# A change to a kernel

A Trainium2 kernel in raw Bass. Each change is traced through the code before it is run; then its result is given, and at the end why.

## The inputs

From the reference program:

~~~python
D_MODEL = 2048
BATCH = 1
SEQ = 256
DEPTH = 2
DEC_BATCH = 8
DEC_SEQ = 8
PAST_LEN = 2048
PAGE_SIZE = 128
N_MIXERS = 2
N_CONV_LAYERS = (DEPTH + 1) // 2
N_MLSTM_LAYERS = DEPTH // 2
CONV_WIDTH = 31
CONV_STATE = CONV_WIDTH - 1
N_HEADS = 8
DV_HEAD = D_MODEL // N_HEADS
DQK_HEAD = DV_HEAD // 2
CHUNK = 64
D_FF = -(-8 * D_MODEL // (3 * 256)) * 256
RMS_EPS = 1e-6
LN_EPS = 1e-5
kernel_name = 'hybrid_conformer_conv_mlstm_decoder_step'
_drawn_inputs = setup_inputs
def setup_inputs(seed: int = 0) -> dict:
    key = jax.random.key(seed)
    ks = iter(jax.random.split(key, 40))
    def nrm(shape, scale):
        return scale * jax.random.normal(next(ks), shape, jnp.float32)
    D = D_MODEL
    NC, NM = N_CONV_LAYERS, N_MLSTM_LAYERS
    HK = N_HEADS * DQK_HEAD
    HV = N_HEADS * DV_HEAD
    return {
        'x_prompt': nrm((BATCH, SEQ, D), 1.0),
        'x_sample': nrm((DEC_BATCH, DEC_SEQ, D), 1.0),
        'cache_conv': nrm((NC, DEC_BATCH, CONV_STATE, D), 0.5),
        'state_C': nrm((NM, DEC_BATCH, N_HEADS, DQK_HEAD, DV_HEAD), 0.3),
        'state_n': nrm((NM, DEC_BATCH, N_HEADS, DQK_HEAD), 0.3),
        'state_m': nrm((NM, DEC_BATCH, N_HEADS), 0.5),
        'conv_w_pw1': nrm((NC, D, 2 * D), D ** -0.5),
        'conv_b_pw1': nrm((NC, 2 * D), 0.02),
        'conv_w_dw': nrm((NC, CONV_WIDTH, D), CONV_WIDTH ** -0.5),
        'conv_b_dw': nrm((NC, D), 0.02),
        'conv_ln_g': 1.0 + nrm((NC, D), 0.05),
        'conv_ln_b': nrm((NC, D), 0.02),
        'conv_w_pw2': nrm((NC, D, D), D ** -0.5),
        'conv_b_pw2': nrm((NC, D), 0.02),
        'mlstm_w_q': nrm((NM, D, HK), D ** -0.5),
        'mlstm_w_k': nrm((NM, D, HK), D ** -0.5),
        'mlstm_w_v': nrm((NM, D, HV), D ** -0.5),
        'mlstm_w_o': nrm((NM, D, HV), D ** -0.5),
        'mlstm_w_i': nrm((NM, D, N_HEADS), D ** -0.5),
        'mlstm_b_i': -3.0 + nrm((NM, N_HEADS), 0.1),
        'mlstm_w_f': nrm((NM, D, N_HEADS), D ** -0.5),
        'mlstm_b_f': 3.0 + nrm((NM, N_HEADS), 0.1),
        'mlstm_g_norm': 1.0 + nrm((NM, HV), 0.05),
        'mlstm_w_out': nrm((NM, HV, D), HV ** -0.5),
        'ffn_w_gate': nrm((DEPTH, D, D_FF), D ** -0.5),
        'ffn_w_up': nrm((DEPTH, D, D_FF), D ** -0.5),
        'ffn_w_down': nrm((DEPTH, D_FF, D), D_FF ** -0.5),
        'norm_mix_pre': 1.0 + nrm((DEPTH, D), 0.05),
        'norm_mix_post': 1.0 + nrm((DEPTH, D), 0.05),
        'norm_ffn_pre': 1.0 + nrm((DEPTH, D), 0.05),
        'norm_ffn_post': 1.0 + nrm((DEPTH, D), 0.05),
    }
def setup_inputs(seed=0):
    import zlib
    import numpy as np
    out = dict(_drawn_inputs(seed))
    spreads = {}
    factors = {}
    for name, (base, spread) in spreads.items():
        noise = np.random.default_rng([zlib.crc32(name.encode()), seed]).standard_normal(out[name].shape)
        drawn = base * np.exp(spread * noise) if base else spread * noise
        out[name] = __import__('jax').numpy.asarray(drawn.astype(out[name].dtype))
    for name, factor in factors.items():
        out[name] = (out[name] * factor).astype(out[name].dtype)
    return out
~~~

## The kernel

This version passes the check below. Parts that the changes do not touch are left out, as marked.

~~~python
from contextlib import ExitStack
import concourse.bass as bass
from concourse import mybir
ALU = mybir.AluOpType
ACT = mybir.ActivationFunctionType
F32 = mybir.dt.float32
F32R = mybir.dt.float32r
P = 128
BIG = -1.0e30
AHEAD = 3
SLOTS = 4
BANKS = 4
# ... lines 13 to 28 left out
def trunk_kernel(
    nc: bass.Bass,
    x_prompt: bass.AP, x_sample: bass.AP, cache_conv: bass.AP, state_C: bass.AP, state_n: bass.AP,
    state_m: bass.AP, conv_w_pw1: bass.AP, conv_b_pw1: bass.AP, conv_w_dw: bass.AP,
    conv_b_dw: bass.AP, conv_ln_g: bass.AP, conv_ln_b: bass.AP, conv_w_pw2: bass.AP,
    conv_b_pw2: bass.AP, mlstm_w_q: bass.AP, mlstm_w_k: bass.AP, mlstm_w_v: bass.AP,
    mlstm_w_o: bass.AP, mlstm_w_i: bass.AP, mlstm_b_i: bass.AP, mlstm_w_f: bass.AP,
    mlstm_b_f: bass.AP, mlstm_g_norm: bass.AP, mlstm_w_out: bass.AP, ffn_w_gate: bass.AP,
    ffn_w_up: bass.AP, ffn_w_down: bass.AP, norm_mix_pre: bass.AP, norm_mix_post: bass.AP,
    norm_ffn_pre: bass.AP, norm_ffn_post: bass.AP,
    y_prompt: bass.AP, y_sample: bass.AP, conv_prompt: bass.AP, conv_sample: bass.AP,
    C_prompt: bass.AP, n_prompt: bass.AP, m_prompt: bass.AP,
    C_sample: bass.AP, n_sample: bass.AP, m_sample: bass.AP,
):
    _, TP, D = x_prompt.shape
    B, L, _ = x_sample.shape
    TS = B * L
    T = TP + TS
    C = D // P
    _, _, H, DK, DV = state_C.shape
# ... lines 49 to 71 left out
    with ctx:
        def sem(name):
            return ctx.enter_context(nc.semaphore(name))
        at = [(nc.sbuf_base + 63) // 64 * 64]
        def sb(name, shape, dt=F32, place=None):
            size = 4
            for n in shape[1:]:
                size *= n
            where = at[0] if place is None else place[0]
            nxt = (where + size + 31) // 32 * 32
            if place is None:
                at[0] = nxt
            else:
                place[0] = nxt
            return nc.alloc_sbuf_tensor_at(name, list(shape), dt, offset=where)
# ... lines 87 to 90 left out
        xg = sb("xg", [P, C, T], place=[at[0] - 2 * C * T * 4])
        assert at[0] % 32 == 0 and (C * T * 4) % 32 == 0
        branch_at = [at[0]]
# ... lines 94 to 99 left out
        diags_a = sb("diags_a", [P, 16, P], place=[hi_at + SLOTS * 1024 * 2])
        diags_b = sb("diags_b", [P, 16, P], place=[lo_at + SLOTS * 1024 * 2])
# ... lines 102 to 108 left out
        ident = sb("ident", [P, P])
        ones = sb("ones", [P, P])
        fold = sb("fold", [P, TS])
        eps = sb("eps", [P, 2])
        rx = sb("rx", [P, T])
        rp = sb("rp", [P, T])
        root = sb("root", [P, T])
# ... lines 116 to 119 left out
        acc2 = sb("acc2", [P, 2, T], place=[at[0] - 2 * T * 4])
# ... lines 121 to 127 left out
        mask_p = sb("mask_p", [P, TP])
        mask_s = sb("mask_s", [TS, TS])
# ... lines 130 to 132 left out
        u_smp = sb("u_smp", [P, C, B, TAIL + L], place=here)
        u_rows_at = here[0]
        cache_rows = sb("cache_rows", [B // 2 * TAIL, 2, D], place=here)
        u_spare = [u_rows_at]
        u_rows = sb("u_rows", [TS + TAIL, D], place=u_spare)
        u_new = sb("u_new", [P, C, TS + TAIL], place=u_spare)
        assert u_spare[0] <= here[0]
        u_prm_at = here[0]
        u_prm = sb("u_prm", [P, C, TAIL + TP], place=here)
        x_rows2 = sb("x_rows2", [TS, D], place=[u_prm_at])
        assert here[0] <= shared_end
        x_rows = sb("x_rows", [P, 2, D], place=[branch_at[0]])
        wdw_rows = sb("wdw_rows", [P, 4, P], place=here)
        assert here[0] <= shared_end
        spare = [xl_at]
        pair = lambda name, *shape: sb(name, [P, *shape], place=spare)
        WIN, LANES, WSLOTS = TAIL + L, TP // L + B, 3
# ... lines 150 to 155 stand in the diff
        qT = cell("qT", [P, T])
        kT = cell("kT", [P, T])
        vT = cell("vT", [P, 2, T])
        v_tok = cell("v_tok", [P, 3, DV + 1])
        kw = cell("kw", [P, 3, DK])
        kw_seq = cell("kw_seq", [TS, B, DK])
# ... lines 162 to 168 stand in the diff
        qn = cell("qn", [P, TS])
        g_state = cell("g_state", [P, B])
        hq = cell("hq", [P, 2, T])
        Cn_prm = cell("Cn_prm", [P, DV + B + 1])
        c_tok = cell("c_tok", [P, 3, H])
        gr_tok = cell("gr_tok", [P, 3, H])
        tC = cell("tC", [P, 2, T])
        n0T = cell("n0T", [P, B * H])
        n_new = cell("n_new", [P, B * H + H])
        assert here[0] <= shared_end, (here[0], shared_end)
        here = [shared_at]
        row = lambda name, n=T: sb(name, [H, n], place=here)
# ... lines 181 to 183 left out
        m_row = sb("m_row", [H, T], place=[tB_at])
        assert here[0] <= shared_at + C * T * 4
        here = [shared_at]
        y_rows = sb("y_rows", [P, 3, D], place=here)
        PS = ctx.enter_context(nc.psum_tensor("PS", [P, 8, 512], F32))
# ... lines 189 to 203 left out
        def vec(name, c, n=1):
            return vcol[:, bass.ds(c + v_at[name], n)]
        raw_in = [sem(f"raw_in{s}") for s in range(SLOTS)]
        hi_done, lo_done, units_used = sem("hi_done"), sem("lo_done"), sem("units_used")
        bank_done = sem("bank_done")
        banks_read = sem("banks_read")
        x_in = [sem("x_in0"), sem("x_in1")]
        vec_in, wdw_in, cache_in, gates_in, C0_in = (sem(n) for n in ("vec_in", "wdw_in", "cache_in", "gates_in", "C0_in"))
        consts_ready, vec_turned, vec_ready = sem("consts_ready"), sem("vec_turned"), sem("vec_ready")
        x_even = sem("x_even")
        x_turned, cache_turned, cache_ready = sem("x_turned"), sem("cache_turned"), sem("cache_ready")
        prep_scaled, prep_front, prep_act = sem("prep_scaled"), sem("prep_front"), sem("prep_act")
        prep_sq, prep_hi, prep_lo, prep_sum = sem("prep_sq"), sem("prep_hi"), sem("prep_lo"), sem("prep_sum")
        pair_sum = sem("pair_sum")
        stat_sum, stat_root, stat_inv, ln_step = sem("stat_sum"), sem("stat_root"), sem("stat_inv"), sem("ln_step")
        sums_clear = sem("sums_clear")
        br_out, br_sq, br_acc = sem("br_out"), sem("br_sq"), sem("br_acc")
        up_gate, up_silu, up_prod, up_hi, h_ready = (sem(n) for n in ("up_gate", "up_silu", "up_prod", "up_hi", "h_ready"))
        glu_in, glu_sig, u_laid, conv_step, conv_sq, conv_sum = (
            sem(n) for n in ("glu_in", "glu_sig", "u_laid", "conv_step", "conv_sq", "conv_sum"))
        diag_ready, tail_u, tail_mm, tail_step, tail_out = (
            sem(n) for n in ("diag_ready", "tail_u", "tail_mm", "tail_step", "tail_out"))
        mean_sum, mean_sq = sem("mean_sum"), sem("mean_sq")
        u_packed, u_turned, u_copied, u_out = sem("u_packed"), sem("u_turned"), sem("u_copied"), sem("u_out")
        gate_mm, row_dve, row_act, row_turned, row_cols, n0_turned = (
# ... lines 229 to 235 stand in the diff
        inter_done, inter_ready = sem("inter_done"), sem("inter_ready")
        hq_ready, hq_sq, hq_sum, hq_ln, hq_rs, hn_ready = (
            sem(n) for n in ("hq_ready", "hq_sq", "hq_sum", "hq_ln", "hq_rs", "hn_ready"))
        Cp_done, Cp_read, Cs_done, C_new, n_scaled, n_done = (
            sem(n) for n in ("Cp_done", "Cp_read", "Cs_done", "C_new", "n_scaled", "n_done"))
        o_gate = sem("o_gate")
        C_out, Cp_out, m_out, n_turned, n_copied, y_turned, y_copied, y_out, stored = (
            sem(n) for n in ("C_out", "Cp_out", "m_out", "n_turned", "n_copied", "y_turned", "y_copied", "y_out", "stored"))
        CACHE_TURNS = {2: [0], 3: [1], 4: [2, 3], 5: [4], 6: [5, 6], 7: [7]}
# ... lines 245 to 260 left out
        def tail_weights(j, slot):
            quads = raw[:, slot, :, :].rearrange("p k (r n) -> p (k r) n", r=2)
            w = conv_w_pw1[0].rearrange("(k p) n -> p k n", p=P)[:, 4 * (j % 4):4 * (j % 4) + 4, :]
            col = (C - 2 + j // 4) * P
            yield quads[:, :, 0:P], w[:, :, col:col + P]
            yield quads[:, :, P:2 * P], w[:, :, D + col:D + col + P]
# ... lines 267 to 270 left out
        def weight_dmas(p, g, j, slot):
# ... lines 272 to 274 left out
            if p.name == "pw1":
                w = rows2(conv_w_pw1[0], 2 * j)
                yield raw[:, slot, :, 0:half], w[:, :, bass.ds(g * half, half)]
                yield raw[:, slot, :, half:2 * half], w[:, :, bass.ds(g * half + D, half)]
            elif p.name[:2] == "up":
                l, s0 = int(p.name[2]), seg_of[p.name[3]] * P
                yield raw[:, slot, :, 0:half], rows2(ffn_w_gate[l], 2 * j)[:, :, bass.ds(g * half + s0, half)]
                yield raw[:, slot, :, half:2 * half], rows2(ffn_w_up[l], 2 * j)[:, :, bass.ds(g * half + s0, half)]
            elif p.name == "qkv":
                yield raw[:, slot, :, 0:P], rows2(mlstm_w_q[0], 2 * j)[:, :, bass.ds(g * P, P)]
                yield raw[:, slot, :, P:2 * P], rows2(mlstm_w_k[0], 2 * j)[:, :, bass.ds(g * P, P)]
                yield raw[:, slot, :, 2 * P:4 * P], rows2(mlstm_w_v[0], 2 * j)[:, :, bass.ds(g * DV, DV)]
            else:
                w, first = {"pw2": (conv_w_pw2[0], 0), "o": (mlstm_w_o[0], 0), "out": (mlstm_w_out[0], 0)}.get(
                    p.name) or (ffn_w_down[int(p.name[4])], seg_of[p.name[5]])
                w = rows2(w, first + 2 * j)[:, :, bass.ds(g * 512, 512)]
# ... lines 291 to 298 left out
        def _(sp):
# ... lines 300 to 313 left out
            for p in phases:
# ... lines 315 to 320 left out
                with sp.Fori(first, p.groups // per - (p.name == "pw1")) as it:
# ... lines 322 to 335 left out
        def _(pool):
            g = nc.gpsimd
            g.memset(ident[:, :], 0.0).then_inc(consts_ready, 1)
            pool.wait_ge(consts_ready, 1)
            g.affine_select(out=ident[:, :], in_=ident[:, :], compare_op=ALU.not_equal, fill=1.0, base=0,
                            pattern=[[-1, P]], channel_multiplier=1).then_inc(consts_ready, 1)
            g.memset(ones[:, :], 1.0).then_inc(consts_ready, 1)
# ... lines 343 to 354 left out
            pool.dma_start(conv_sample[0, :, 0:TAIL - L, :], cache_conv[0, :, L:TAIL, :]).then_inc(stored, 16)
# ... lines 356 to 364 left out
            g.memset(mask_p[:, :], 0.0)
            g.memset(mask_s[:, :], 0.0)
            g.memset(seg[:, :], 1.0).then_inc(masks_ready, 1)
            pool.wait_ge(masks_ready, 1)
            g.affine_select(out=mask_p[:, :], in_=mask_p[:, :], compare_op=ALU.is_ge, fill=BIG, base=0,
                            pattern=[[1, TP]], channel_multiplier=-1)
            g.affine_select(out=mask_s[:, :], in_=mask_s[:, :], compare_op=ALU.is_ge, fill=BIG, base=0,
                            pattern=[[1, TS]], channel_multiplier=-1)
            g.affine_select(out=seg[:, :], in_=seg[:, :], compare_op=ALU.is_ge, fill=0.0, base=0,
                            pattern=[[-L, B]], channel_multiplier=1).then_inc(masks_ready, 1)
            pool.wait_ge(masks_ready, 2)
            g.affine_select(out=mask_s[:, :], in_=mask_s[:, :], compare_op=ALU.is_ge, fill=BIG, base=0,
                            pattern=[[-L, B], [0, L]], channel_multiplier=1)
            last = g.affine_select(out=seg[:, :], in_=seg[:, :], compare_op=ALU.is_ge, fill=0.0, base=L - 1,
                                   pattern=[[L, B]], channel_multiplier=-1)
            last.then_inc(masks_ready, 1)
            pool.wait_ge(masks_ready, 3)
            g.tensor_copy(fold[0:TS, :], ident[0:TS, 0:TS]).then_inc(fold_ready, 1)
            pool.wait_ge(fold_ready, 1)
            g.tensor_copy(fold[TS:2 * TS, :], ident[TS:2 * TS, TS:2 * TS]).then_inc(fold_ready, 1)
# ... lines 385 to 396 left out
            for b in range(B):
                pool.dma_start(conv_sample[0, b, TAIL - L:TAIL, :], u_rows[b * L:(b + 1) * L, :]).then_inc(u_out, 16)
# ... lines 399 to 402 left out
            g.memset(v_tok[:, :, DV:DV + 1], 1.0)
            g.memset(keep_row[:, :], 1.0)
            g.memset(cut_row[:, :], 0.0).then_inc(masks_ready, 1)
            pool.wait_ge(masks_ready, 4)
            g.memset(keep_row[:, 0:1], 0.0)
            g.memset(keep_row[:, TP:T:L], 0.0)
            g.memset(cut_row[:, 0:1], BIG)
            g.memset(cut_row[:, TP:T:L], BIG).then_inc(masks_ready, 1)
            pool.wait_ge(row_dve, M_STEPS)
# ... lines 412 to 419 stand in the diff
                pool.wait_ge(Cp_out, h * 16 + 16)
# ... lines 421 to 427 stand in the diff
            pool.dma_start(n_sample[0].rearrange("b h k -> (b h) k"), vrows[0:B * H, 0, :]).then_inc(stored, 16)
            pool.dma_start(n_prompt[0].rearrange("b h k -> (b h) k"), vrows[B * H:B * H + H, 0, :]).then_inc(stored, 16)
            pool.wait_ge(Cp_out, 16 * H)
            pool.wait_ge(C_out, 16 * H)
            pool.wait_ge(m_out, 32)
            pool.wait_ge(u_out, 16 * (B + 1))
            pool.wait_ge(stored, 16 * 3)
        def window(p, w, split, before):
            fixed = isinstance(w, int)
# ... lines 437 to 455 left out
        def _(act):
# ... lines 457 to 482 left out
            def plain_out(p, local, group):
                wait_bank(act, p, local, BANKS - 1)
                b = bank_of(group)
                s.activation(branch[:, bass.ds(local * BANKS, BANKS), :], PS[:, bass.ds(b, BANKS), 0:T],
# ... lines 487 to 490 left out
            def up_second_half(e, chunk):
                act.wait_ge(up_prod, e + 1)
                s.activation(hh[:, bass.ds(chunk, 2), :], tB[:, :, :], ACT.Copy).then_inc(up_hi, 1)
# ... lines 494 to 501 left out
            def lay_window(c):
# ... lines 503 to 505 left out
                past = bass.AP(tensor=u_prm, offset=c * (TAIL + TP), ap=[[C * (TAIL + TP), P], [1, WIN], [L, TP // L]])
                s.activation(grid[:, :, 0:TP // L], past, ACT.Copy)
                s.activation(grid[:, :, TP // L:LANES], u_smp[:, c, :, :].rearrange("p b t -> p t b"),
# ... lines 509 to 513 left out
            def lay_diags():
                for i in range(2):
                    for d, j in tail_taps(i):
                        s.activation(diag(d), ident[:, :], ACT.Copy, scale=vec("w_dw", C - 2 + i + j * C)).then_inc(diag_ready, 1)
# ... lines 518 to 537 left out
            def prep(name, j):
# ... lines 539 to 548 left out
                elif name == "pw2":
# ... lines 550 to 552 left out
                    for i in range(2):
                        c = 2 * j + i
                        last = s.activation(sq[:, j % 2, i, :].rearrange("p (l t) -> p t l", t=L),
# ... lines 556 to 563 left out
            def preps(name, then=()):
                out = {j: [lambda j=j: prep(name, j)] for j in range(C // 2)}
                out[C // 2] = list(then)
                return out
            def stat_rx(k, group):
                b = BANKS * (group % 2)
                cut = 512 - T
                stat(k, (PS[:, b, T:512], root[:, 0:cut]), (PS[:, b + 1, T:2 * T - cut], root[:, cut:T]))
# ... lines 572 to 608 left out
            for b in range(B):
                s.activation(u_new[:, :, b * L:(b + 1) * L], u_smp[:, :, b, TAIL:TAIL + L], ACT.Copy)
# ... lines 611 to 616 left out
            s.activation(root[:, :], root[:, :], ACT.Sqrt, bias=eps[:, 1:2]).then_inc(stat_root, 1)
# ... lines 618 to 630 left out
            def ffn(l, k_stat, prev):
# ... lines 632 to 634 left out
                before[0] = [lambda: squares(prev, prev.groups - 1, a.group0 - 1),
                             lambda: stat(k_stat, (PS[:, bank, 0:T], root[:, :]))] + before[0]
                window(a, 0, split, before)
                for up, down, start in ((a, da, 0), (b, db, 0)):
# ... lines 639 to 650 left out
                    with act.Fori(1 if up is b else 2, up.groups - 1) as w:
# ... lines 652 to 660 left out
            def row_gates():
                act.wait_ge(row_dve, 4)
                s.activation(f_abs[:, :], f_abs[:, :], ACT.Exp, scale=-1.0).then_inc(row_act, 1)
                act.wait_ge(row_act, 1)
                s.activation(f_abs[:, :], f_abs[:, :], ACT.Ln, bias=1.0).then_inc(row_act, 1)
                act.wait_ge(row_dve, M_STEPS)
                s.activation(rows[:, T + TS:2 * T + TS], m_row[:, :], ACT.Exp, scale=-1.0)
                act.wait_ge(row_dve, M_STEPS + 3)
                s.activation(rows[:, T:T + TS], rows[:, T:T + TS], ACT.Exp)
                s.activation(gr_row[:, :], gr_row[:, :], ACT.Exp).then_inc(row_act, 1)
            def cell_top(h):
                act.wait_ge(decay_in, h + 1)
                s.activation(prob[:, :], prob[:, :], ACT.Exp)
                s.activation(prob_s[:, :], prob_s[:, :], ACT.Exp).then_inc(decay_exp, 1)
                act.wait_ge(kv_turned, h + 1)
                s.activation(v_tok[:, 0:2, 0:DV], PS[:, 5, :].rearrange("p (t v) -> p t v", t=2), ACT.Copy).then_inc(v_ready, 1)
            def cell_den(h):
# ... lines 678 to 680 left out
                s.activation(root[:, :], PS[:, 6, 0:T], ACT.Abs).then_inc(den_abs, 1)
                act.wait_ge(hq_ready, h + 1)
                s.activation(sq[:, 0, :, :], hq[:, :, :], ACT.Square).then_inc(hq_sq, 1)
            def cell_norm(h):
                act.wait_ge(hq_sum, h + 1)
                s.activation(root[:, :], PS[:, 6, 0:T], ACT.Ln, bias=eps[:, 0:1], scale=1.0 / DV).then_inc(hq_ln, 1)
                act.wait_ge(hq_ln, h + 1)
                s.activation(root[:, :], root[:, :], ACT.Exp, scale=-0.5).then_inc(hq_rs, 1)
# ... lines 689 to 694 left out
            before[0] = [lambda: squares(ph["down0b"], ph["down0b"].groups - 1, p.group0 - 1),
                         lambda: stat(5, (PS[:, bank, 0:T], root[:, :]))] + before[0]
            window(p, 0, split, before)
            with act.Fori(1, p.groups) as w:
# ... lines 699 to 701 left out
            def o_gates(local):
                act.wait_ge(banks_read, ph["o"].group0 + local + 1)
                s.activation(branch[:, bass.ds(local * BANKS, BANKS), :], branch[:, bass.ds(local * BANKS, BANKS), :],
# ... lines 705 to 725 left out
        def _(dve):
# ... lines 727 to 733 left out
            def fence():
                dve.wait_ge(lo_done, done[0])
# ... lines 736 to 753 left out
            def inverse(k, dst, src=None):
                dve.wait_ge(stat_root, ROOTS[k])
                v.reciprocal(dst[:, :], root[:, :]).then_inc(stat_inv, 1)
                dve.wait_ge(stat_inv, k)
            def up_part1(p, local):
# ... lines 759 to 761 left out
                v.tensor_tensor(tA[:, :, :], PS[:, bass.ds(b, 2), 0:T], wide(rx), ALU.mult).then_inc(up_gate, 1)
                wait_bank(dve, p, local, 3)
                v.tensor_tensor(tB[:, :, :], PS[:, bass.ds(b + 2, 2), 0:T], wide(rx), ALU.mult).then_inc(banks_read, 1)
# ... lines 765 to 768 left out
            def up_part3(e, chunk):
                dve.wait_ge(up_hi, e + 1)
                v.tensor_tensor(hl[:, bass.ds(chunk, 2), :], tB[:, :, :], hh[:, bass.ds(chunk, 2), :].bitcast(F32),
                                ALU.subtract).then_inc(h_ready, 1)
            def glu_in_part(local, group):
                b = bank_of(group)
                wait_bank(dve, ph["pw1"], local, 1)
                v.tensor_tensor(tA[:, :, :], PS[:, bass.ds(b, 2), 0:T], wide(rx), ALU.mult)
                wait_bank(dve, ph["pw1"], local, 3)
                v.tensor_tensor(tB[:, :, :], PS[:, bass.ds(b + 2, 2), 0:T], wide(rx), ALU.mult).then_inc(glu_in, 1)
            def glu_out_part(local):
                for i in range(2):
# ... lines 781 to 784 left out
                    last = v.scalar_tensor_tensor(
                        out=u_smp[:, c, :, TAIL:TAIL + L], in0=tA[:, i, TP:T].rearrange("p (b t) -> p b t", b=B),
# ... lines 787 to 804 left out
            def tail_glu_in(i):
                dve.wait_ge(units_used, UNSPLIT - 4 * (1 - i))
                v.tensor_tensor(tA[:, i, :], PS[:, BANKS + 2 * i, 0:T], rx[:, :], ALU.mult)
                v.tensor_tensor(tB[:, i, :], PS[:, BANKS + 2 * i + 1, 0:T], rx[:, :], ALU.mult).then_inc(glu_in, 1)
            def tail_glu_out(i):
# ... lines 810 to 813 left out
                last = v.scalar_tensor_tensor(
                    out=u_smp[:, c, :, TAIL:TAIL + L], in0=tA[:, i, TP:T].rearrange("p (b t) -> p b t", b=B),
# ... lines 816 to 863 left out
            def prep_front_part(name, j):
# ... lines 865 to 871 left out
                elif name in ("up0a", "qkv", "up1a", "end"):
                    post = {"up0a": "mix_post0", "qkv": "ffn_post0", "up1a": "mix_post1", "end": "ffn_post1"}[name]
                    k = posts.index(name)
                    for n in ((0, 1) if j == 0 else (j + 1,) if j + 1 < C // 2 else ()):
                        pair = slice(2 * n, 2 * n + 2)
                        v.tensor_tensor(branch[:, pair, :], branch[:, pair, :], wide(rp), ALU.mult).then_inc(prep_scaled, 1)
# ... lines 878 to 882 left out
                elif name == "pw2":
# ... lines 884 to 886 left out
                    v.tensor_tensor(branch[:, two, :], branch[:, two, :], wide(rp), ALU.mult).then_inc(prep_front, 1)
# ... lines 888 to 911 left out
            def preps(name, first=(), then=()):
# ... lines 913 to 921 left out
                out[n] = out.get(n, []) + list(then)
# ... lines 923 to 939 left out
            window(first, 0, split, preps("pw1", then=[zero_past, lambda: inverse(1, rx)]))
# ... lines 941 to 953 left out
            v.scalar_tensor_tensor(out=root[:, :], in0=PS[:, 3, 0:T], scalar=1.0 / D, in1=tA[:, 1, :],
                                   op0=ALU.mult, op1=ALU.subtract).then_inc(ln_step, LN_VAR - 1)
            less_mean(0)
            inverse(2, rp)
            before = preps("pw2", then=[lambda: clear_acc()])
# ... lines 959 to 964 left out
            def looped(p, make, start=1):
                with dve.Fori(start, p.groups - 1) as w:
# ... lines 967 to 972 left out
            def ffn(l, k_inv, prev):
                a, da, b, db = (ph[f"{n}{l}{s_}"] for s_ in "ab" for n in ("up", "down"))
                window(a, 0, split, preps(f"up{l}a", first=[lambda: add_squares(prev, prev.groups - 1),
                                                           lambda: inverse(k_inv, rp)]))
                for up, down in ((a, da), (b, db)):
# ... lines 978 to 985 left out
                    else:
# ... lines 987 to 990 left out
                        before[C // 4] = [lambda: inverse(k_inv + 1, rx), lambda: up_part1(a, 0)]
# ... lines 992 to 1004 left out
            def steps():
# ... lines 1006 to 1013 left out
                v.scalar_tensor_tensor(out=i_row[:, :], in0=PS[0:H, 6, 0:T], scalar=1.0, in1=rx[0:H, :], op0=ALU.mult, op1=ALU.mult)
                link(v.tensor_tensor(f_row[:, :], PS[f32, 6, 0:T], rx[f32, :], ALU.mult))
# ... lines 1016 to 1019 left out
                dve.wait_ge(row_act, 2)
# ... lines 1021 to 1024 left out
                v.tensor_scalar(rows[:, 0:TP], cum_row[:, 0:TP], 0.0, None, ALU.max)
                m0_wide = m0[:, :].rearrange("h (b t) -> h b t", t=1).broadcast_to([H, B, L])
                by_seq = lambda ap: ap.rearrange("h (b t) -> h b t", b=B)
                link(v.tensor_tensor(by_seq(rows[:, TP:T]), by_seq(cum_row[:, TP:T]), m0_wide, ALU.max))
                link(v.tensor_tensor(m_row[:, :], b_row[:, :], rows[:, 0:T], ALU.add))
                assert k[0] == M_STEPS, k[0]
                link(v.tensor_tensor(by_seq(rows[:, T:T + TS]), m0_wide, by_seq(rows[:, TP:T]), ALU.subtract))
                link(v.tensor_scalar(gr_row[:, 0:TP], c_row[:, 0:TP], rows[:, TP - 1:TP], None, ALU.subtract))
                m_last = rows[:, TP + L - 1:T:L].rearrange("h (b t) -> h b t", t=1).broadcast_to([H, B, L])
                link(v.tensor_tensor(by_seq(gr_row[:, TP:T]), by_seq(c_row[:, TP:T]), m_last, ALU.subtract))
                dve.wait_ge(row_turned, 1)
                cols = lambda r, k: PS[0:r, 5, k:k + 3 * H].rearrange("p (t h) -> p t h", t=3)
                for k0, dst in ((0, c_tok), (3 * H, gr_tok)):
                    v.tensor_copy(dst[:, 0:2, :], cols(P, k0)[:, 0:2, :])
                    v.tensor_copy(dst[0:TS, 2, :], cols(TS, k0)[:, 2, :])
                v.tensor_copy(n0T[:, :], PS[:, 5, 6 * H:6 * H + B * H]).then_inc(row_cols, 1)
                dve.wait_ge(row_cols, 1)
            def w_if_scale():
                dve.wait_ge(gates_in, 16 * 6)
# ... lines 1044 to 1052 stand in the diff
                                       op0=ALU.mult, op1=ALU.mult).then_inc(qkv_read, 1)
                wait_bank(dve, ph["qkv"], h, 1)
                v.tensor_tensor(kT[:, :], PS[:, 1, 0:T], rx[:, :], ALU.mult).then_inc(qkv_read, 1)
            def v_out(h):
                for i in range(2):
                    wait_bank(dve, ph["qkv"], h, 2 + i)
# ... lines 1059 to 1081 stand in the diff
                v.tensor_copy(v_tok[0:TS, 2, 0:DV], PS[0:TS, 4, 2 * P:4 * P]).then_inc(kw_ready, 1)
                dve.wait_ge(kw_ready, h * 2 + 2)
                v.tensor_tensor(kw_seq[:, :, :], kw[0:TS, 2, :].rearrange("s (a k) -> s a k", a=1).broadcast_to([TS, B, DK]),
                                seg[:, :].rearrange("s (b a) -> s b a", a=1).broadcast_to([TS, B, DK]), ALU.mult).then_inc(kw_seq_ready, 1)
                dve.wait_ge(decay_exp, h + 1)
                dve.wait_ge(scores, h + 1)
                v.tensor_tensor(prob[:, :], prob[:, :], PS[:, 7, 0:3 * P], ALU.mult)
# ... lines 1089 to 1095 stand in the diff
                dve.wait_ge(num_done, h + 1)
                v.tensor_tensor(hq[:, :, :], PS[:, 4:6, 0:T], wide(tC[:, 1, :]), ALU.mult).then_inc(hq_ready, 1)
            def cell_squares(h):
                dve.wait_ge(hq_sq, h + 1)
                v.tensor_tensor(sq[:, 1, 0, :], sq[:, 0, 0, :], sq[:, 0, 1, :], ALU.add).then_inc(hq_add, 1)
            def cell_norm(h):
                dve.wait_ge(hq_rs, h + 1)
                for i in range(2):
                    last = v.scalar_tensor_tensor(out=hn[:, h * 2 + i, :], in0=hq[:, i, :],
                                                  scalar=vec("g_mh", h * 2 + i), in1=root[:, :], op0=ALU.mult, op1=ALU.mult)
                last.then_inc(hn_ready, 1)
                n_head = lambda t: t[:, 0:B * H].rearrange("p (b h) -> p h b", b=B)[:, bass.ds(h, 1), :].rearrange("p h b -> p (h b)")
                v.tensor_tensor(tC[:, 0, 0:B], n_head(n0T), g_state[:, :], ALU.mult).then_inc(n_scaled, 1)
                dve.wait_ge(n_scaled, h + 1)
                dve.wait_ge(Cp_read, h + 1)
                v.tensor_tensor(n_head(n_new), tC[:, 0, 0:B], Cn_prm[:, DV + 1:DV + 1 + B], ALU.add)
                v.tensor_copy(n_new[:, bass.ds(h + B * H, 1)], Cn_prm[:, DV:DV + 1]).then_inc(n_done, 1)
            def cell_state(h, pair):
                dve.wait_ge(Cs_done, h * (B // 2) + (pair // 2 * 2 + 2))
                for i in range(2):
                    b = pair + B // 2 * i
                    v.scalar_tensor_tensor(out=C0[:, b, :], in0=C0[:, b, :], scalar=g_state[:, b:b + 1],
                                           in1=PS[:, 5 + 2 * i, pair % 2 * DV:(pair % 2 + 1) * DV], op0=ALU.mult, op1=ALU.add).then_inc(C_new, 1)
            def cell_before(h, last=False):
                return {1: [lambda: cell_top(h)], 3: [lambda: cell_den(h)],
# ... lines 1121 to 1129 stand in the diff
                done[0] = w * p.units + (p.unit0 + AHEAD - UNSPLIT)
                window(p, w, split, cell_before(w - 1))
            p = ph["o"]
            done[0] = p.unit0 + AHEAD - UNSPLIT
            window(p, 0, split, cell_before(H - 1, last=True))
            def o_out(local, group):
                four = slice(local * BANKS, (local + 1) * BANKS)
                wait_bank(dve, ph["o"], local, 3)
                b = bank_of(group) if local else 0
                v.tensor_tensor(branch[:, four, :], PS[:, b:b + BANKS, 0:T], wide(rx, BANKS), ALU.mult).then_inc(banks_read, 1)
# ... lines 1140 to 1144 left out
            window(p, 0, split, preps("out", first=[lambda: o_out(C // 4 - 1, p.group0 - 1)],
                                      then=[lambda: clear_acc()]))
# ... lines 1147 to 1153 left out
            inverse(9, rp)
# ... lines 1155 to 1157 left out
        def _(pe):
            mm, turn = nc.tensor.matmul, nc.tensor.transpose
            def unit(p, g_bank, j, slot, quad, n, rhs_hi, rhs_lo, free=None):
# ... lines 1161 to 1165 left out
                for m in range(BANKS):
# ... lines 1167 to 1170 left out
                    for kk in range(2):
                        k = 2 * j + kk
                        begin, end = k == 0, last_unit and kk == 1
                        if p is ph["pw1"]:
                            ins = mm(out, raw[:, slot, kk, cols], xg[:, k, :], start=begin, stop=end, skip_group_check=True)
                            continue
                        mm(out, hi[:, slot, kk, cols], rhs_hi[:, k, :], start=begin, stop=False, skip_group_check=True)
                        mm(out, hi[:, slot, kk, cols], rhs_lo[:, k, :], start=False, stop=False, skip_group_check=True)
                        ins = mm(out, lo[:, slot, kk, cols], rhs_hi[:, k, :], start=False, stop=end, skip_group_check=True)
# ... lines 1180 to 1182 left out
            def group(p, g, before=None, single=False, rep=0):
# ... lines 1184 to 1188 left out
                if single and not (p is ph["qkv"] and isinstance(g, int) and g == 0):
                    heads = g if p is ph["qkv"] else H
                    free = lambda m: (qkv_read, heads * 3 + (m - 2)) if m < BANKS - 1 else (banks_read, glob)
# ... lines 1192 to 1201 left out
            def phase(p, first=None, single=False):
# ... lines 1203 to 1206 left out
                with pe.Fori(start, p.groups) as g:
                    group(p, g, None, single)
            def sum_over_features(out, src, **kw_):
                return mm(out, ones[:, :], src, skip_group_check=True, **kw_)
# ... lines 1211 to 1232 left out
            def prep_windows(name, then=()):
                out = {j: [lambda j=j: wait_preps(name, j)] for j in range(C // 2)}
                out[C // 2] = list(then)
                return out
            pe.wait_ge(consts_ready, 5)
            def x_turn(c):
# ... lines 1239 to 1243 left out
                for t in range(2):
                    turn(PS[:, 4 + c % 2, t * P:(t + 1) * P], x_rows[:, t, cols], ident[:, :])
                turn(PS[:, 4 + c % 2, TP:T], x_rows2[:, cols], ident[0:TS, 0:TS]).then_inc(x_turned, 1)
            def wdw_turn():
                pe.wait_ge(wdw_in, 16 * 4)
                for k in range(4):
                    n = min(P, n_wdw - k * P)
                    ins = turn(PS[:, 7, k * P:k * P + n], wdw_rows[0:n, k, :], ident[0:n, 0:n])
# ... lines 1252 to 1255 left out
            for k in range(2):
                ins = turn(PS[:, 0, k * P:k * P + vec_rows[k]], vrows[0:vec_rows[k], k, :], ident[0:vec_rows[k], 0:vec_rows[k]])
            ins.then_inc(vec_turned, 1)
            def cache_turn(j):
# ... lines 1260 to 1266 left out
                for i in range(2):
                    c = 2 * j + i
                    for r in range(2):
                        ins = turn(PS[:, 6 + j % 2, (2 * i + r) * half:(2 * i + r + 1) * half], cache_rows[:, r, c * P:(c + 1) * P],
                                   ident[0:half, 0:half])
# ... lines 1272 to 1284 left out
            with pe.Fori(2, p.groups - 1) as g:
# ... lines 1286 to 1288 left out
            for j in range(p.units):
# ... lines 1290 to 1292 left out
                for m in range(2):
                    for kk in range(4):
                        k = 4 * (j % 4) + kk
                        ins = mm(PS[:, BANKS + 2 * half + m, 0:T], quads[:, kk, m * P:(m + 1) * P], xg[:, k, :],
                                 start=k == 0, stop=k == C - 1, skip_group_check=True)
# ... lines 1298 to 1303 left out
            for i in range(2):
                c = C - 2 + i
                pe.wait_ge(u_laid, c + 1)
                for d, j in tail_taps(i):
                    ins = mm(PS[:, i, 0:T], diag(d), u_win[:, c % WSLOTS, j * LANES:j * LANES + T],
                             start=j == W - PE_TAPS[i], stop=j == W - 1, skip_group_check=True)
# ... lines 1310 to 1323 left out
            for k in range(C // 4):
                for i in range(4):
                    ins = turn(PS[0:TS + TAIL, 4 + k, i * P:(i + 1) * P], u_new[:, 4 * k + i, :], ident[:, :])
# ... lines 1327 to 1329 left out
            with pe.Fori(1, p.groups) as g:
                group(p, g)
            def ffn(l, no):
# ... lines 1333 to 1336 left out
                with pe.Fori(2, a.groups) as g:
# ... lines 1338 to 1341 left out
                with pe.Fori(1, da.groups) as g:
                    group(da, g)
                phase(b_)
                with pe.Fori(0, db.groups // 2) as it:
# ... lines 1346 to 1350 left out
            def gates(j):
                if j == 0:
                    pe.wait_ge(w_if_ready, 2)
                for c in (2 * j, 2 * j + 1):
                    ins = mm(PS[0:40, 6, 0:T], w_if[:, c, :], x[:, c, :], start=(c == 0), stop=(c == C - 1), skip_group_check=True)
                if j == C // 2 - 1:
                    ins.then_inc(gate_mm, 1)
            def turn_rows():
                pe.wait_ge(fold_ready, 2)
                pe.wait_ge(row_act, 3)
                for k0, src in ((0, c_row), (3 * H, gr_row)):
                    for t in range(3):
                        n = P if t < 2 else TS
# ... lines 1364 to 1371 stand in the diff
                mm(PS[0:TS, 7, 3 * P:3 * P + TS], kT[:, TP:T], qT[:, TP:T], start=False, stop=True, skip_group_check=True).then_inc(scores, 1)
                for t in range(2):
                    turn(PS[:, 4, t * P:(t + 1) * P], kT[:, t * P:(t + 1) * P], ident[:, :])
                    for i in range(2):
                        if t and i:
                            pe.wait_ge(qw_ready, h + 1)
                        turn(PS[:, 5, (2 * t + i) * P:(2 * t + i + 1) * P], vT[:, i, t * P:(t + 1) * P], ident[:, :])
                for i in range(2):
                    turn(PS[0:TS, 4, (2 + i) * P:(3 + i) * P], vT[:, i, TP:T], ident[:, :])
                turn(PS[0:TS, 6, T + TS:T + TS + P], kT[:, TP:T], ident[:, :]).then_inc(kv_turned, 1)
            def cell_num(h):
                pe.wait_ge(prob_ready, h + 1)
                pe.wait_ge(kw_seq_ready, h + 1)
                pe.wait_ge(v_ready, h + 1)
                pe.wait_ge(qn_ready, h + 1)
                pe.wait_ge(C0_in, h * 16 + 16)
                def intra(bank, lhs):
                    mm(PS[:, bank, 0:TP], lhs(0, P), prob[:, 0:TP], start=True, stop=False, skip_group_check=True)
                    mm(PS[:, bank, P:TP], lhs(1, P), prob[:, TP:TP + P], start=False, stop=False, skip_group_check=True)
                    mm(PS[:, bank, TP:T], lhs(2, TS), prob_s[:, :], start=False, stop=False, skip_group_check=True)
                for b in range(B):
                    half = slice(b % 2 * TS, (b % 2 + 1) * TS)
# ... lines 1394 to 1400 stand in the diff
                intra(6, lambda t, n: ones[0:n, :])
                mm(PS[:, 6, TP:T], ones[:, :], qn[:, :], start=False, stop=True, skip_group_check=True).then_inc(den_done, 1)
                intra(5, lambda t, n: v_tok[0:n, t, half(1)])
                for i in range(2):
                    ins = mm(PS[:, 4 + i, TP:T], inter[:, half(i)], fold[:, :], start=False, stop=True,
                             skip_group_check=True)
                ins.then_inc(num_done, 1)
            def state_pair(h, pair):
                for i in range(2):
                    tokens = slice(i * TS // 2, (i + 1) * TS // 2)
                    ins = mm(PS[:, 5 + 2 * i, pair % 2 * DV:(pair % 2 + 1) * DV], kw_seq[tokens, pair + B // 2 * i, :],
                             v_tok[tokens, 2, 0:DV], start=pair % 2 == 0, stop=True, skip_group_check=True)
                ins.then_inc(Cs_done, 1)
            def cell_norm(h):
                pe.wait_ge(hq_add, h + 1)
                mm(PS[:, 6, 0:T], ones[:, :], sq[:, 1, 0, :], start=True, stop=True, skip_group_check=True).then_inc(hq_sum, 1)
                mm(PS[:, 4, 0:DV + 1], kw[:, 0, :], v_tok[:, 0, :], start=True, stop=False, skip_group_check=True)
                mm(PS[:, 4, 0:DV + 1], kw[:, 1, :], v_tok[:, 1, :], start=False, stop=True, skip_group_check=True)
                mm(PS[:, 4, DV + 1:DV + 1 + B], kw[0:TS, 2, :], seg[:, :], start=False, stop=True,
                   skip_group_check=True).then_inc(Cp_done, 1)
# ... lines 1421 to 1435 left out
            with pe.Fori(2, p.groups) as g:
# ... lines 1437 to 1441 left out
            turn(PS[0:B * H + H, 7, 0:P], n_new[:, :], ident[:, :]).then_inc(n_turned, 1)
            pe.wait_ge(n_copied, 1)
            with pe.Fori(1, o.groups) as g:
# ... lines 1445 to 1450 left out
            for k in range(C // 4):
                pe.wait_ge(prep_front, C // 2 * prep_no["end"] + 2 * k + 2)
                for t in range(3):
# ... lines 1454 to 1457 left out
                    for c in range(4):
                        ins = turn(PS[0:n, i % 8, c * P:(c + 1) * P], x[:, 4 * k + c, t * P:t * P + n], ident[:, :])
# ... lines 1460 to 1465 left out
def kernel(**inputs):
# ... lines 1467 to 1479 left out
    for name in _INS:
        a = np.ascontiguousarray(inputs[name])
        arrays[f"in_{name}"] = a
        args.append(nc.dram_tensor(f"in_{name}", a.shape, mybir.dt.from_np(a.dtype), kind="ExternalInput").ap())
    for name, shape in outs:
        args.append(nc.dram_tensor(f"out_{name}", shape, F32, kind="ExternalOutput").ap())
# ... lines 1486 to 1488 left out
~~~

## The check

Each version is built for the chip and then run in the instruction-level simulator with its race detector on. The run must end, and the outputs must be finite and agree with the reference within bounds. A version can fail by a data race, a semaphore race, a deadlock, NaN or inf, wrong values, a read of memory that it has not written, or a refusal by the build. The simulator fills memory that was never written with NaN and refuses most reads of bytes that still belong to an earlier tile. The race detector takes semaphore waits and drains, with what follows from them, as order. Queue order serves between TensorE's matmuls and transposes, except in the row-tile case below; on another engine it does not order a compute instruction's write after an earlier compute instruction's read, whatever the distance. It also counts as data races, when nothing orders them, two engines on one PSUM bank and 32-partition quadrant, reads included; two matmuls from different row tiles of one tiling mode into one bank and quadrant; and two Pool instructions in which different Q7 cores both read or both write the same 16 partitions, the cores being counted from each operand's start partition. A wait on an engine's compute instruction covers its earlier compute instructions. Most reads of SBUF or PSUM bytes last written under another tensor's name are refused, padding included.

## Change 1, to the kernel above

~~~diff
--- before.py
+++ after.py
@@ -150,6 +150,8 @@
         u_win = pair("u_win", WSLOTS, WIN * LANES)
         assert spare[0] <= xl_at + C * T * 4
         assert here[0] <= shared_end
+        tab = sb("tab", [P, 2, 2 * T + TS], place=[branch_at[0] + C // 2 * T * 4])
+        rows_out = nc.dram_tensor("rows_out", [H, 2 * T + TS], F32, kind="Internal").ap()
         here = [shared_at]
         cell = lambda name, shape: sb(name, shape, place=here)
         hn = cell("hn", [P, C, T])
@@ -162,7 +164,6 @@
         prob = cell("prob", [P, 3 * P])
         prob_s = cell("prob_s", [TS, TS])
         rows = cell("rows", [H, 2 * T + TS])
-        rows_h = cell("rows_h", [H, 2 * T + TS])
         C0 = cell("C0", [P, B, DV])
         qw_seq = cell("qw_seq", [P, B, TS])
         inter = cell("inter", [2 * TS, DV])
@@ -229,7 +230,7 @@
             sem(n) for n in ("gate_mm", "row_dve", "row_act", "row_turned", "row_cols", "n0_turned"))
         fold_ready, qkv_read, hq_add = sem("fold_ready"), sem("qkv_read"), sem("hq_add")
         masks_ready, w_if_ready = sem("masks_ready"), sem("w_if_ready")
-        head_rows, tables, scores, kv_turned = sem("head_rows"), sem("tables"), sem("scores"), sem("kv_turned")
+        tab_in, tab_out, scores, kv_turned = sem("tab_in"), sem("tab_out"), sem("scores"), sem("kv_turned")
         decay_in, decay_exp, qw_ready, qn_ready = sem("decay_in"), sem("decay_exp"), sem("qw_ready"), sem("qn_ready")
         kw_ready, kw_seq_ready, v_ready, prob_ready = sem("kw_ready"), sem("kw_seq_ready"), sem("v_ready"), sem("prob_ready")
         den_done, den_abs, den_max, den_inv, num_done = (sem(n) for n in ("den_done", "den_abs", "den_max", "den_inv", "num_done"))
@@ -412,8 +413,20 @@
             with nc.allow_non_contiguous_dma(reason="64 stabilisers"):
                 pool.dma_start(m_prompt.rearrange("l b h -> h (l b)"), m_row[:, TP - 1:TP]).then_inc(m_out, 16)
                 pool.dma_start(m_sample[0].rearrange("b h -> h b"), m_row[:, TP + L - 1:T:L]).then_inc(m_out, 16)
+            def table(h):
+                if h:
+                    pool.wait_ge(tab_in, 16 * h)
+                pool.dma_start(tab[:, h % 2, :], rows_out[h:h + 1, :].broadcast_to([P, 2 * T + TS])).then_inc(tab_in, 16)
+            pool.wait_ge(row_act, 3)
+            pool.dma_start(rows_out[:, :], rows[:, :]).then_inc(tab_out, 16)
+            pool.wait_ge(tab_out, 16)
+            table(0)
+            table(1)
             def states(h, last):
                 pool.wait_ge(C_new, h * B + B)
+                if h + 2 < H:
+                    pool.wait_ge(den_max, h + 1)
+                    table(h + 2)
                 pool.wait_ge(Cp_read, h + 1)
                 pool.dma_start(C_prompt[0, 0, bass.ds(h, 1), :, :].rearrange("h k v -> k (h v)"), Cn_prm[:, 0:DV]).then_inc(Cp_out, 16)
                 pool.dma_start(C_sample[0, :, bass.ds(h, 1), :, :].rearrange("b h k v -> k (b h) v"), C0[:, :, :]).then_inc(C_out, 16)
@@ -421,7 +434,7 @@
                 pool.wait_ge(C_out, h * 16 + 16)
                 if not last:
                     pool.dma_start(C0[:, :, :], state_C[0, :, bass.ds(h + 1, 1), :, :].rearrange("b h k v -> k (b h) v")).then_inc(C0_in, 16)
-            with pool.Fori(0, H - 1) as h:
+            for h in range(H - 1):
                 states(h, False)
             states(H - 1, True)
             pool.wait_ge(n_copied, 1)
@@ -1044,9 +1057,6 @@
                 g_pre = vcol[:, v_at["mix_pre1"]:v_at["mix_pre1"] + C].rearrange("p (c n) -> p c n", n=1).broadcast_to([P, C, 40])
                 v.tensor_tensor(w_if[:, :, :], w_if[:, :, :], g_pre, ALU.mult).then_inc(w_if_ready, 1)
             w_if_scale()
-            def head_out(h):
-                fence()
-                v.tensor_scalar(rows_h[:, :], rows[:, :], ident[0:H, bass.ds(h, 1)], None, ALU.mult).then_inc(head_rows, 1)
             def qk_out(h):
                 wait_bank(dve, ph["qkv"], h, 0)
                 v.scalar_tensor_tensor(out=qT[:, :], in0=PS[:, 0, 0:T], scalar=float(DK) ** -0.5, in1=rx[:, :],
@@ -1059,23 +1069,24 @@
                     v.tensor_tensor(vT[:, i, :], PS[:, 2 + i, 0:T], rx[:, :], ALU.mult).then_inc(
                         banks_read if i else qkv_read, 1)
             def cell_top(h):
-                dve.wait_ge(tables, h + 1)
+                dve.wait_ge(tab_in, h * 16 + 16)
+                t_h = tab[:, h % 2, :]
                 col = lambda t, n, r=P: t[0:r, n, bass.ds(h, 1)]
-                v.scalar_tensor_tensor(out=prob[:, 0:TP], in0=mask_p[:, :], scalar=col(c_tok, 0), in1=PS[:, 6, 0:TP],
+                v.scalar_tensor_tensor(out=prob[:, 0:TP], in0=mask_p[:, :], scalar=col(c_tok, 0), in1=t_h[:, 0:TP],
                                        op0=ALU.add, op1=ALU.subtract)
-                v.scalar_tensor_tensor(out=prob[:, TP:TP + P], in0=mask_p[:, 0:P], scalar=col(c_tok, 1), in1=PS[:, 6, P:TP],
+                v.scalar_tensor_tensor(out=prob[:, TP:TP + P], in0=mask_p[:, 0:P], scalar=col(c_tok, 1), in1=t_h[:, P:TP],
                                        op0=ALU.add, op1=ALU.subtract)
-                v.scalar_tensor_tensor(out=prob_s[:, :], in0=mask_s[:, :], scalar=col(c_tok, 2, TS), in1=PS[0:TS, 6, TP:T],
+                v.scalar_tensor_tensor(out=prob_s[:, :], in0=mask_s[:, :], scalar=col(c_tok, 2, TS), in1=t_h[0:TS, TP:T],
                                        op0=ALU.add, op1=ALU.subtract).then_inc(decay_in, 1)
-                v.tensor_copy(g_state[:, :], PS[:, 6, T + L - 1:T + TS:L])
                 by_seq = lambda ap: ap.rearrange("p (b t) -> p b t", b=B)
                 qw = bass.AP(tensor=qw_seq, offset=0, ap=[[B * TS, P], [TS + L, B], [1, L]])
-                v.tensor_tensor(qw, by_seq(qT[:, TP:T]), by_seq(PS[:, 6, T:T + TS]), ALU.mult).then_inc(qw_ready, 1)
+                v.tensor_tensor(qw, by_seq(qT[:, TP:T]), by_seq(t_h[:, T:T + TS]), ALU.mult).then_inc(qw_ready, 1)
                 dve.wait_ge(qw_ready, h + 1)
                 n_head = n0T[:, :].rearrange("p (b h) -> p h b", b=B)[:, bass.ds(h, 1), :].rearrange("p h b -> p (h b)")
                 v.tensor_tensor(by_seq(qn[:, :]), qw,
                                 n_head.rearrange("p (b t) -> p b t", t=1).broadcast_to([P, B, L]), ALU.mult).then_inc(qn_ready, 1)
                 dve.wait_ge(kv_turned, h + 1)
+                v.tensor_copy(g_state[:, :], t_h[:, T + L - 1:T + TS:L])
                 v.tensor_scalar(kw[0:TS, 2, :], PS[0:TS, 6, T + TS:T + TS + P], col(gr_tok, 2, TS), None, ALU.mult).then_inc(kw_ready, 1)
                 for t in range(2):
                     v.tensor_scalar(kw[:, t, :], PS[:, 4, t * P:(t + 1) * P], col(gr_tok, t), None, ALU.mult)
@@ -1089,7 +1100,7 @@
                 v.tensor_tensor(prob_s[:, :], prob_s[:, :], PS[0:TS, 7, 3 * P:3 * P + TS], ALU.mult).then_inc(prob_ready, 1)
             def cell_den(h):
                 dve.wait_ge(den_abs, h + 1)
-                v.tensor_tensor(tC[:, 0, :], root[:, :], PS[:, 7, 0:T], ALU.max).then_inc(den_max, 1)
+                v.tensor_tensor(tC[:, 0, :], root[:, :], tab[:, h % 2, T + TS:2 * T + TS], ALU.max).then_inc(den_max, 1)
                 dve.wait_ge(den_max, h + 1)
                 v.reciprocal(tC[:, 1, :], tC[:, 0, :]).then_inc(den_inv, 1)
                 dve.wait_ge(den_inv, h + 1)
@@ -1121,9 +1132,9 @@
                         4: [lambda: cell_squares(h), lambda: cell_state(h, 0), lambda: cell_state(h, 1)],
                         5: [lambda: cell_norm(h)], 6: [lambda: cell_state(h, 2)],
                         7: [lambda: cell_state(h, 3)] + ([] if last else [
-                            lambda: qk_out(h + 1), lambda: head_out(h + 1), lambda: v_out(h + 1)])}
+                            lambda: qk_out(h + 1), lambda: v_out(h + 1)])}
             before = preps("qkv", first=[lambda: add_branch(ph["down0b"], ph["down0b"].groups - 1, p.group0 - 1),
-                                         lambda: inverse(5, rp)], then=[lambda: inverse(6, rx), lambda: qk_out(0), lambda: v_out(0), steps, lambda: head_out(0)])
+                                         lambda: inverse(5, rp)], then=[lambda: inverse(6, rx), lambda: qk_out(0), lambda: v_out(0), steps] )
             window(p, 0, split, before)
             window(p, 1, split, cell_before(0))
             with dve.Fori(2, p.groups) as w:
@@ -1364,8 +1375,6 @@
                         turn(PS[0:n, 5, k0 + t * H:k0 + (t + 1) * H], src[:, t * P:t * P + n], ident[0:H, 0:H])
                 turn(PS[:, 5, 6 * H:6 * H + B * H], n0_rows[:, :], ident[0:B * H, 0:B * H]).then_inc(row_turned, 1)
             def cell_top(h):
-                pe.wait_ge(head_rows, h + 1)
-                mm(PS[:, 6, 0:T + TS], ones[0:H, :], rows_h[:, 0:T + TS], start=True, stop=True, skip_group_check=True).then_inc(tables, 1)
                 pe.wait_ge(banks_read, h + (ph["qkv"].group0 + 1))
                 mm(PS[:, 7, 0:TP], kT[:, 0:P], qT[:, 0:TP], start=True, stop=True, skip_group_check=True)
                 mm(PS[:, 7, TP:TP + P], kT[:, P:TP], qT[:, P:TP], start=False, stop=True, skip_group_check=True)
@@ -1394,7 +1403,6 @@
                     ins = mm(PS[half, 6, 0:DV], qw_seq[:, b, :], C0[:, b, :], start=(b < 2), stop=(b >= B - 2),
                              skip_group_check=True)
                 ins.then_inc(inter_done, 1)
-                mm(PS[:, 7, 0:T], ones[0:H, :], rows_h[:, T + TS:2 * T + TS], start=True, stop=True, skip_group_check=True)
                 half = lambda i: slice(i * P, (i + 1) * P)
                 intra(4, lambda t, n: v_tok[0:n, t, half(0)])
                 pe.wait_ge(inter_ready, h + 1)
~~~

### Trace

1. Hunks in order.
 - (a) Adds `tab` [P, 2, 704] inside `branch`'s bytes, and DRAM `rows_out` [8, 704].
 - (b) Drops `rows_h`.
 - (c) Semaphores `head_rows, tables` become `tab_in, tab_out`.
 - (d) Pool writes `rows` to DRAM and reads it back broadcast, one head per `tab` slot.
 - (e) Pool's head loop is unrolled.
 - (f) DVE's `head_out` goes.
 - (g) DVE `cell_top` reads `t_h`, waits on `tab_in`, and copies `g_state` later.
 - (h) `cell_den` reads `tab` instead of bank 7.
 - (i) The `head_out` calls go.
 - (j) PE `cell_top` loses `wait_ge(head_rows, h + 1)` and the bank 6 matmul.
 - (k) `cell_num` loses a bank 7 matmul.

2. Placement. C=16 and T=320, so `C // 2 * T * 4` is 10240. `tab` takes 2*704*4 = 5632 bytes, hence 10240 to 15872 from `branch_at[0]`. A branch of [P, 16, 320] at that place would span 20480 bytes, so `tab` would lie in chunks 8 to 12; its declaration is left out. Can old branch readers still be active? Pool waits `row_act` 3. ACT issues that after `row_dve, M_STEPS + 3`, and DVE's `steps` comes last in `preps("qkv", ..., then=[...])`, after the additions from branch. The chain orders them.

3. At the far end, `o_out` writes `branch[:, four, :]`; local 2 is chunks 8 to 11, over `tab`. Head 7's last `tab` read is in `cell_den(7)`, followed by `dve.wait_ge(den_max, h + 1)`. `o_out` is issued later on DVE, so the write after read has a wait. No printed read of branch there precedes its rewriting.

4. `rows` as a DMA source: columns 0:320 are DVE's, with a later `link`. Columns 320:384 are ACT's Exp, and 384:704 ACT's Exp of `m_row`. `row_act` 3 sits on the later `gr_row` Exp and covers both, and ACT waited for DVE. All 704 columns are written. `pool.wait_ge(tab_out, 16)` then orders the DRAM write before the reads; the Trainium skill's DMA page says only the full count means the data has landed.

5. `tab_in` counts. table(0) issues without a wait. table(1) waits 16, table(2) waits 32, table(7) waits 112. Only one of these DMAs is in flight, so DVE's waits 16, 32, 128 each have one meaning.
 Slot reuse: table(2) overwrites slot 0 after `den_max` 1, and head 0's `t_h` reads and the `cell_den` read all precede that increment. table(7) waits `den_max` 6 in states(5), freeing slot 1 from head 5.
 Does this loop on itself? states(h) waits on head h and loads h+2, while DVE's head h+1 uses a table loaded in states(h-1). For head 7, states(5) supplies it. No cycle.

6. Operands. `tab[:, h % 2, :]` has h = w - 1 in the Fori. `hn[:, h * 2 + i, :]` already indexes with such a value. `in1=t_h[...]` is SBUF fp32 and legal on DVE. `tab[:, h % 2, T + TS:2 * T + TS]` has 320 columns, matching `root`. The DMA is same-dtype with a broadcast source, which is allowed.

7. `g_state` write after read: cell_state(h-1, 3) reads it as scalar on DVE. The copy now follows `dve.wait_ge(kv_turned, h + 1)`. PE raises that after `banks_read, h + group0 + 1`, incremented by v_out(h), itself issued after cell_state(h-1, 3). Ordered. `prob`, `qw_seq` and `qn` are read by PE before `num_done`, for which DVE waits; `kw` is rewritten after `kv_turned`.

8. Bank 7 without the removed matmul: scores open with start=True at `PS[:, 7, 0:TP]`. DVE reads them before `prob_ready`. state_pair reopens with `start=pair % 2 == 0`. Nothing depended on the cleared bits. Bank 6 is reopened by b<2 with start=True on each half, then by intra(6). The `kT` turn into bank 6 overwrites, as a transpose.

9. The removed PE wait. For h ≥ 1, `banks_read` from v_out(h) follows all DVE reads of head h-1, among them state reads of banks 5 and 7 and `hq` from banks 4 and 5, and ACT's bank 6 read through `hq_rs`. Losing `head_rows` costs nothing there.

10. For h = 0 the order in `then` is `inverse(6, rx)`, qk_out(0), v_out(0), `steps`. So the increment that takes `banks_read` to group0+1 is issued before `steps` begins. The old head_out(0) came after `steps`, so `head_rows` ≥ 1 also meant that `steps` was over. What does `steps` touch? PE's turn_rows writes bank 5 columns 0 to 111 plus 64 from `6 * H` = 48 and raises `row_turned`; DVE then copies `cols(P, k0)` and `PS[:, 5, 6 * H:6 * H + B * H]`, ending in `row_cols`. Those reads run up to column 111 of bank 5.

11. What does PE do after `row_turned`? cell_top(0): the `banks_read` wait is already met, then three bank 7 matmuls, then `turn(PS[:, 4, 0:P], kT...)`, then for t=0, i=0 `turn(PS[:, 5, 0:P], vT[:, 0, 0:P], ...)`. The next wait, `if t and i: pe.wait_ge(qw_ready, h + 1)`, guards, of the bank 5 turns, only the fourth. The first writes columns 0:128, exactly those that DVE copies into `c_tok`, `gr_tok` and `n0T`. Nothing printed in cell_top orders it after `row_cols`.

12. Could the weight split order it? DVE runs AHEAD = 3 units in front, and qk_out(0) needs group 0 finished, so the splits for group 1's first three units appear to be issued before `steps`. PE's `lo_done` waits for those units would not show that `steps` has ended. The bank frees for group 1 (`qkv_read` 3+(m-2), `banks_read`) also come from qk_out and v_out. A split wait would help only if PE ran cell_top(0) after its fourth unit; that placement, and any PE wait on `row_cols`, is in lines left out. The one printed wait on `row_cols` is DVE's own.

13. Does another path close it? `row_act` 3 precedes turn_rows, hence the copies. `tab_in` is waited for only by DVE and Pool. `w_if_ready` and `gate_mm` are earlier. So a PE write and DVE reads of one bank and all quadrants stand unordered, which the Trainium skill's PSUM page calls a collision if they happen at once; even late copies would read `vT` data.

14. Weighing: the DRAM round trip, slot reuse, `g_state` and later heads are closed by printed waits. The open fault is head 0's bank 5 turn against the `row_cols` copies, formerly held by `head_rows`. No hang or build refusal is visible before it. The forecast is a data race, with doubt for a wait or placement in the lines left out.

Verdict before the run: it fails with a data race (chance of passing: 36 in 100).

### Result

The version failed with a data race.

~~~text
RaceCondition: Single-core race (core 0)
READ(qT_95) without proper synchronization with prior op WRITE(qT_95) which is DVE instruction #1176, but this READ is only synchronized with DVE instructions through #1167.
Prior Instruction I-6763 : DVE TensorScalarPtr wait:S[bank_done]>=130 out=[dt.float32@qT_95_set:[[320, 128], [1, 320]]] in=[dt.float32@PS_set:[[4096, 128], [1, 320]], 0.08838834764831845, dt.float32@rx_67_set:[[320, 128], [1, 320]]] op0=AluOpType.mult reverse0=False op1=AluOpType.mult reverse1=False apply_transpose=False is_tensor_scalar_addr=False is_scalar_tensor_tensor=True is_tensor_tensor_scan=False negate_second_output=False  update:S[qkv_read]++1
Current Instruction I-6829 : DVE TensorTensor out=[dt.float32@qw_seq_105_set:[[512, 128], [72, 8], [1, 8]]] in=[dt.float32@qT_95_set+256:[[320, 128], [1, 64]], dt.float32@tab_93_set:R[DVE_tmp_6834][[1408, 128], [1, 64]]] op=AluOpType.mult  update:S[qw_ready]++1
~~~

## Trying a fix

The message names two DVE instructions: #1176 writes qT in `qk_out(h)` and increments `qkv_read`; I-6829 reads qT columns 256 to 319 for `qw`. DVE is known complete only through #1167. Previously `head_out(h)` followed `qk_out(h)`, its `head_rows` increment released PE's table matmul, and DVE waited for `tables`, thereby covering the qT write. The change replaced that with `dve.wait_ge(tab_in, h * 16 + 16)`, which Pool's DMA satisfies independently of `qk_out(h)`. For head 0 the `steps` waits lie between; later heads lack them. The repair needs a completion wait before `qw`. Each head increments `qkv_read` three times, for qT, kT and half of vT, so 3h+3 is the count. The top of DVE `cell_top` serves every head. No other printed read there shows this slip.

~~~diff
--- before.py
+++ after.py
@@ -1071,4 +1071,5 @@
             def cell_top(h):
                 dve.wait_ge(tab_in, h * 16 + 16)
+                dve.wait_ge(qkv_read, h * 3 + 3)
                 t_h = tab[:, h % 2, :]
                 col = lambda t, n, r=P: t[0:r, n, bass.ds(h, 1)]
~~~

Count 3h+3 is reached before `cell_top(h)` is issued to wait, and it covers the qT write; head h+1's increments come after the wait, so neither a deadlock nor a semaphore race should appear. The reported pair seems to belong to a head after 0, so the bank 5 race forecast for head 0 likely has an order in left-out lines. Later reuse of branch bytes and a hidden second race remain the risks, smaller than the evidence for passing. Chance of passing: 79 in 100.

The patched version passed the check.

The run confirms that the wait closes the `qT` race and the check found no second fault behind it; the patched version was not run on a chip. Before `qw`, 3h+1 would serve; 3h+3 at the top also holds the `prob` operations for `kT` and half of `vT`. "Count 3h+3 is reached before" the wait is false: those increments are issued before it, not necessarily complete. The order for bank 5 was a guess at left-out lines.

## Why change 1 failed

The check decides the case: DVE issue order alone does not order a read after a write. Before the change `dve.wait_ge(tables, h + 1)` protected these lines. The Trainium skill's VectorE page agrees that such a read needs a semaphore. It also measured that one intervening DVE op removes the staleness, and here the `kT`, `vT` and `prob` operations intervene, so by that measurement only the checker objects.

The trace in hindsight. The forecast of a data race was right, but by a wrong cause: steps 10 to 14 settled on PE's bank 5 turn against the `row_cols` copies. The patched version keeps those lines and adds only the `qkv_read` wait on DVE, so step 13's "stand unordered" is refuted in the simulator; the order likely lies in left-out lines, as step 12 allowed.

Step 9's "Losing `head_rows` costs nothing there" holds for the banks it lists, but the step missed what `head_rows` carried to DVE's own later reads. Step 14's "later heads are closed by printed waits" is false for `qT`. Step 11's "exactly those that DVE copies" is false: the turn writes 128 columns, the copies reach column 111. Step 10's "columns 0 to 111 plus 64" should be 0 to 47 plus 64. Step 12 rested on unseen placement.

To carry over. When a wait is removed or replaced, list which earlier accesses it covered, the waiting engine's own among them, and see that each later access that conflicts with one of them is still ordered after it.
